# A change to a kernel

A Trainium2 kernel in Tile. Each change is traced through the code before it is run; then its result is given, and at the end why.

## The inputs

From the reference program:

~~~python
D_MODEL = 1024
BATCH = 1
SEQ = 1024
DEPTH = 1
MEM_LEN = 256
EPS = 1e-6
HEAD_DIM = 64
ATTN_WIDTH = D_MODEL // 2
ATTN_Q_HEADS = ATTN_WIDTH // HEAD_DIM
ATTN_KV_HEADS = 2
ATTN_REP = ATTN_Q_HEADS // ATTN_KV_HEADS
KV_WIDTH = ATTN_KV_HEADS * HEAD_DIM
WINDOW = 128
ATTN_BLOCK = 128
SGU_WIDTH = D_MODEL - ATTN_WIDTH
SGU_GROUP_DIM = 64
SGU_GROUPS = SGU_WIDTH // SGU_GROUP_DIM
SGU_CHUNK = 128
IN_WIDTH = ATTN_WIDTH + 2 * KV_WIDTH + 2 * SGU_WIDTH
X_HEADS = 4
X_HEAD_DIM = D_MODEL // X_HEADS
N_GROUPS = 4
EXPERTS_PER_GROUP = 8
N_EXPERTS = N_GROUPS * EXPERTS_PER_GROUP
TOP_K = 2
D_EXPERT = D_MODEL // 2
MOE_BLOCK = 256
kernel_name = "hymba_swa_sgu_memxattn_hmoe"
_drawn_inputs = setup_inputs
def setup_inputs(seed: int = 0) -> dict:
    key = jax.random.key(seed)
    ks = jax.random.split(key, 32)
    f32 = jnp.float32
    nrm = lambda k, shape, s: jax.random.normal(k, shape, f32) * s
    gain = lambda k, n: 1.0 + 0.02 * jax.random.normal(k, (n,), f32)
    return {
        "x": nrm(ks[0], (BATCH, SEQ, D_MODEL), 1.0),
        "mem": nrm(ks[1], (BATCH, MEM_LEN, D_MODEL), 1.0),
        "norm_mix": gain(ks[2], D_MODEL),
        "w_in": nrm(ks[3], (D_MODEL, IN_WIDTH), D_MODEL ** -0.5),
        "q_norm": gain(ks[4], HEAD_DIM),
        "k_norm": gain(ks[5], HEAD_DIM),
        "attn_sinks": nrm(ks[6], (ATTN_Q_HEADS,), 0.5),
        "sgu_norm": gain(ks[7], SGU_WIDTH),
        "sgu_w": nrm(ks[8], (SGU_GROUPS, SGU_CHUNK, SGU_CHUNK), SGU_CHUNK ** -0.5),
        "sgu_b": 1.0 + nrm(ks[9], (SGU_GROUPS, SGU_CHUNK), 0.1),
        "out_norm_attn": gain(ks[10], ATTN_WIDTH),
        "out_norm_sgu": gain(ks[11], SGU_WIDTH),
        "w_out": nrm(ks[12], (D_MODEL, D_MODEL), D_MODEL ** -0.5),
        "norm_cross": gain(ks[13], D_MODEL),
        "norm_mem": gain(ks[14], D_MODEL),
        "w_cq": nrm(ks[15], (D_MODEL, D_MODEL), D_MODEL ** -0.5),
        "w_ck": nrm(ks[16], (D_MODEL, D_MODEL), D_MODEL ** -0.5),
        "w_cv": nrm(ks[17], (D_MODEL, D_MODEL), D_MODEL ** -0.5),
        "cq_norm": gain(ks[18], X_HEAD_DIM),
        "ck_norm": gain(ks[19], X_HEAD_DIM),
        "w_co": nrm(ks[20], (D_MODEL, D_MODEL), D_MODEL ** -0.5),
        "norm_ffn": gain(ks[21], D_MODEL),
        "w_router_group": nrm(ks[22], (D_MODEL, N_GROUPS), D_MODEL ** -0.5),
        "w_router_expert": nrm(ks[23], (N_GROUPS, D_MODEL, EXPERTS_PER_GROUP), D_MODEL ** -0.5),
        "w1": nrm(ks[24], (N_EXPERTS, D_MODEL, D_EXPERT), D_MODEL ** -0.5),
        "w3": nrm(ks[25], (N_EXPERTS, D_MODEL, D_EXPERT), D_MODEL ** -0.5),
        "w2": nrm(ks[26], (N_EXPERTS, D_EXPERT, D_MODEL), D_EXPERT ** -0.5),
    }
def setup_inputs(seed=0):
    import zlib
    import numpy as np
    out = dict(_drawn_inputs(seed))
    spreads = {}
    factors = {'q_norm': 3.453,
     'k_norm': 2.781,
     'attn_sinks': 6.555,
     'sgu_norm': 5.432,
     'out_norm_attn': 2.96,
     'out_norm_sgu': 3.096,
     'norm_cross': 7.906,
     'norm_mem': 7.865,
     'cq_norm': 8.0,
     'ck_norm': 8.0,
     'norm_ffn': 2.772}
    for name, (base, spread) in spreads.items():
        noise = np.random.default_rng([zlib.crc32(name.encode()), seed]).standard_normal(out[name].shape)
        drawn = base * np.exp(spread * noise) if base else spread * noise
        out[name] = __import__('jax').numpy.asarray(drawn.astype(out[name].dtype))
    for name, factor in factors.items():
        out[name] = (out[name] * factor).astype(out[name].dtype)
    return out
~~~

## The kernel

This version passes the check below. Parts that the changes do not touch are left out, as marked.

~~~python
from contextlib import ExitStack, nullcontext
from itertools import chain, islice
import concourse.bass as bass
import concourse.tile as tile
from concourse import mybir
F32 = mybir.dt.float32
R32 = mybir.dt.float32r
BF16 = mybir.dt.bfloat16
I32 = mybir.dt.int32
AF = mybir.ActivationFunctionType
ALU = mybir.AluOpType
AX = mybir.AxisListType
PSUM = bass.MemoryType.PSUM
DRAM = bass.MemoryType.DRAM
P = 128
D = 1024
T = 1024
KB = D // P
# ... lines 19 to 25 stand in the diff
C_W = 62
UNITS = {"ck": 0, "cv": 8, "kv": 16, "q": 18, "g": 22, "u": 26, "out": 30, "cq": 38, "co": 46}
class Pre:
    def __init__(self, tc, a, L, xd):
        self.tc, self.nc, self.a, self.L, self.xd = tc, tc.nc, a, L, xd
        nc = self.nc
        self.c = L["const"].tile([P, C_W], F32, name="cst")
        nc.scalar.dma_start(self.c, a["cst"])
        cp = L["const"]
        self.ident = cp.tile([P, P], F32, name="ident")
# ... lines 36 to 41 stand in the diff
        self.npow = self.z[:, 3:4]
        nc.vector.memset(self.z[:, 0:1], 1.0)
        nc.vector.memset(self.z[0:64, 1:2], 1.0)
        nc.vector.memset(self.z[64:128, 2:3], 1.0)
        nc.scalar.activation(self.z[:, 4:5], self.z[:, 3:4], AF.Gelu_apprx_tanh)
# ... lines 47 to 52 stand in the diff
        self.pending.append(fn)
    def flush(self):
        fns, self.pending = self.pending, []
        for fn in fns:
            fn()
    def load(self, i):
        if i not in self.loaded:
            w = self.L["ring"].tile([P, 1024], F32, name="raw", bufs=3)
            self.nc.sync.dma_start(w, self.a["wp"][:, i, :])
            self.loaded[i] = w
    def unit(self, i):
        nc = self.nc
        self.load(i)
        w = self.loaded.pop(i)
        hi = self.L["ring"].tile([P, 1024], R32, name="whi", bufs=4)
        lo = self.L["ring"].tile([P, 1024], R32, name="wlo", bufs=4)
        nc.scalar.copy(hi, w)
        nc.vector.tensor_sub(lo, w, hi.bitcast(F32))
        return hi, lo
    def split(self, hi, lo, src, gain=None):
        nc = self.nc
        if gain is None:
            nc.scalar.copy(hi, src)
            nc.vector.tensor_sub(lo, src, hi.bitcast(F32))
        else:
            nc.scalar.activation(hi, src, AF.Copy, scale=gain)
            nc.vector.scalar_tensor_tensor(lo, src, gain, hi.bitcast(F32), op0=ALU.mult, op1=ALU.subtract)
    def mm3(self, out, ah, al, bh, bl, start, stop):
        mm = self.nc.tensor.matmul
        mm(out, ah, bh, start=start, stop=False)
        mm(out, ah, bl, start=False, stop=False)
        mm(out, al, bh, start=False, stop=stop)
    def act_set(self, n=8):
        hi = [self.L["act"].tile([P, 512], R32, name="ah%d" % k) for k in range(n)]
        lo = [self.L["act"].tile([P, 512], R32, name="al%d" % k) for k in range(n)]
        return hi, lo
    def group(self, i, hi, lo, tiles, evac, n=512):
        r = 1024 // n
        un = [self.unit(i + u) for u in range(KB // r)]
        for t in tiles:
            ps = self.L["ps"].tile([P, 512], F32, name="mm", bufs=2)
            for k in range(KB):
                wh, wl = un[k // r]
                s = slice((k % r) * n, (k % r + 1) * n)
                self.mm3(ps[:, :n], hi[k][:, t * P:(t + 1) * P], lo[k][:, t * P:(t + 1) * P],
                         wh[:, s], wl[:, s], k == 0, k == KB - 1)
# ... lines 99 to 104 left out
    def block(self, i, hi, lo):
        ps = self.rows(self.unit(i), None, hi, lo, range(KB))
        self.flush()
        return ps
    def rows(self, w, ps, hi, lo, ks):
        if ps is None:
            ps = self.L["ps"].tile([P, 512], F32, name="mm", bufs=2)
        for k in ks:
            s = slice(k * P, (k + 1) * P)
            self.mm3(ps, w[0][:, s], w[1][:, s], hi[k], lo[k], k == 0, k == KB - 1)
        return ps
    def blocks(self, i, hi, lo, first, wait, evac, late=False):
        w, ps = [], []
        n = 4 if late else 2
        for u in range(n):
            w.append(self.unit(i + u))
            p = self.L["ps"].tile([P, 512], F32, name="mm" if u < 2 else "sc", bufs=2)
            if u == 1 and not late:
                wait()
            ps.append(self.rows(w[u], p, hi, lo, first))
# ... lines 125 to 129 left out
        for u in range(n):
            self.rows(w[u], ps[u], hi, lo, range(len(first), KB))
# ... lines 132 to 134 left out
        for c in range(n, KB):
            evac(c, self.block(i + c, hi, lo))
            yield
    def rms(self, out, ss, n, eps=None, keep=None):
        nc = self.nc
        if keep is None:
            keep = self.L["tmp"].tile(list(out.shape), F32, name="msq%d" % out.shape[1], bufs=2)
# ... lines 142 to 145 left out
        nc.gpsimd.tensor_tensor(out, keep, self.npow.to_broadcast(list(out.shape)), op=ALU.pow)
        return keep
    def colsum(self, src):
        pt = self.L["ps"].tile([P, 512], F32, name="tp", bufs=2)
# ... lines 150 to 152 left out
    def rowsq(self, out, src, n):
        nc, L = self.nc, self.L
        st = L["tmp"].tile([P, 4, 2], F32, name="rsq", bufs=2)
        for t in range(n):
            for i in range(2):
                m = L["tmp"].tile([P, 512], F32, name="xr", bufs=4)
# ... lines 159 to 166 left out
    def setup(self):
        nc, a, cp = self.nc, self.a, self.L["const"]
        t = cp.tile([P, 4], F32, name="gk")
# ... lines 170 to 173 left out
        self.nsink = cp.tile([P, 8], F32, name="nsink")
        nc.vector.tensor_scalar(self.nsink, self.col(C_SINK, 8), -1.0, None, op0=ALU.mult)
    def setup_mixer(self):
        nc, a, cp = self.nc, self.a, self.L["early"]
        self.ones = cp.tile([P, P], F32, name="ones")
        nc.vector.memset(self.ones, 1.0)
        self.mask = cp.tile([P, 256], F32, name="mask")
        nc.gpsimd.memset(self.mask, 0.0)
        nc.gpsimd.affine_select(out=self.mask, in_=self.mask, pattern=[[1, 256]], compare_op=ALU.is_gt,
                                fill=NEG, base=0, channel_multiplier=-1)
        nc.gpsimd.affine_select(out=self.mask, in_=self.mask, pattern=[[-1, 256]], compare_op=ALU.is_ge,
                                fill=NEG, base=P, channel_multiplier=1)
        self.sgn = cp.tile([P, 512], F32, name="sgn")
        nc.sync.dma_start(self.sgn, a["sgu_norm"].to_broadcast([P, 512]))
        self.kh = cp.tile([P, 2, 5 * P], R32, name="kh")
        self.kl = cp.tile([P, 2, 5 * P], R32, name="kl")
        nc.vector.memset(self.kh[:, :, :P].bitcast(F32), 0.0)
        nc.vector.memset(self.kl[:, :, :P].bitcast(F32), 0.0)
        self.vv = cp.tile([P, 5, 2, 2, 64], R32, name="vv")
    def mem_stats(self):
        nc, a, L = self.nc, self.a, self.L
        ss = L["const"].tile([P, 8], F32, name="mss")
# ... lines 196 to 201 left out
    def memory(self):
        nc, a, L = self.nc, self.a, self.L
        rs, ep = self.rsm, self.epm
        hi, lo = self.act_set()
        for k in range(KB):
            m = L["tmp"].tile([P, 512], F32, name="xr", bufs=4)
            nc.sync.dma_start(m[:, :256], a["memT"][:, k, :])
            self.split(hi[k][:, :256], lo[k][:, :256], m[:, :256], self.col(C_MEM + k))
        self.md = L["dram"].tile([P, 4, 4, 512], R32, name="md")
        kn, km = {}, {}
        def kev(h2):
            def f(t, ps):
                st = L["tmp"].tile([P, 4], F32, name="kst", bufs=2)
                sq = L["tmp"].tile([P, 512], F32, name="sq", bufs=4)
                for i in range(2):
                    s = slice(i * 256, (i + 1) * 256)
                    nc.scalar.activation(sq[:, s], ps[:, s], AF.Square, accum_out=st[:, i:i + 1])
                n = L["early"].tile([P, 512], F32, name="kn", bufs=2)
                nc.vector.tensor_copy(n, ps)
                self.rms(st[:, 2:4], st[:, 0:2], 256, ep[:, t:t + 1].to_broadcast([P, 2]))
                for i in range(2):
                    s = slice(i * 256, (i + 1) * 256)
                    nc.vector.tensor_scalar(n[:, s], n[:, s], st[:, 2 + i:3 + i], None, op0=ALU.mult)
                kn[t] = n
                if t == 1:
                    a, b = kn[0], kn[1]
                    for i in range(2):
                        s = slice(i * 256, (i + 1) * 256)
                        self.later(lambda i=i, s=s: turn(h2 + i, a[:, s], b[:, s]))
            return f
        def turn(h, n0, n1):
            pt = L["ps"].tile([P, 512], F32, name="tp", bufs=2)
# ... lines 234 to 237 left out
            k = L["mem"].tile([P, 2, 512], R32, name="km", bufs=2)
            for b in range(2):
                s = slice(b * 256, (b + 1) * 256)
                self.split(k[:, 0, s], k[:, 1, s], pt[:, s], self.ckgain[:, b:b + 1])
            nc.gpsimd.dma_start(self.md[:, h, 0:2], k)
        def vev(h2):
            def f(t, ps):
                v = L["mem"].tile([P, 2, 2, 256], R32, name="vm", bufs=1)
# ... lines 246 to 250 left out
        for h in (0, 2):
            yield from self.group(UNITS["ck"] + 2 * h, hi, lo, range(2), kev(h))
        for h in (0, 2):
            yield from self.group(UNITS["cv"] + 2 * h, hi, lo, range(2), vev(h))
    def start(self, hf, first=lambda: None):
        nc, a, L = self.nc, self.a, self.L
        self.hf = hf
        self.xh, self.xl = self.act_set()
        for k in range(KB):
            m = L["tmp"].tile([P, 512], F32, name="sq" if k % 2 else "xr", bufs=4)
# ... lines 261 to 263 left out
            self.split(self.xh[k], self.xl[k], m, self.col(C_MIX + k))
    def x_stats(self, hf):
        nc, a, L = self.nc, self.a, self.L
# ... lines 267 to 274 left out
    def kv(self):
        nc, L, hf = self.nc, self.L, self.hf
# ... lines 277 to 280 left out
        def ev(t, ps):
            s = slice((t + 1) * P, (t + 2) * P)
            st = L["tmp"].tile([P, 4], F32, name="kst4", bufs=2)
            sq = L["tmp"].tile([P, 512], F32, name="sq", bufs=4)
            for g in range(2):
                nc.scalar.activation(sq[:, g * 64:(g + 1) * 64], ps[:, g * 64:(g + 1) * 64], AF.Square,
                                     accum_out=st[:, g:g + 1])
            self.rms(st[:, 2:4], st[:, 0:2], 64, self.epx[:, t:t + 1].to_broadcast([P, 2]))
            n = L["early"].tile([P, 512], F32, name="kn", bufs=2)[:, :256]
            for g in range(2):
                nc.vector.tensor_scalar(n[:, g * P:(g + 1) * P].rearrange("p (r d) -> p r d", r=2),
                                        ps[:, None, g * 64:(g + 1) * 64].to_broadcast([P, 2, 64]),
# ... lines 293 to 297 left out
            pt = L["ps"].tile([P, 512], F32, name="tp", bufs=2)
# ... lines 299 to 301 left out
        yield from self.group(UNITS["kv"], self.xh, self.xl, range(4), ev, 256)
    def q(self):
        nc, L = self.nc, self.L
        def sums(j, sq):
            for t in range(4):
                nc.tensor.matmul(self.qps[:, t, 2 * j:2 * j + 2], sq[:, t * P:(t + 1) * P], self.z[:, 1:3],
                                 start=True, stop=True)
        self.qs = {}
        for j in range(4):
            ps = self.block(UNITS["q"] + j, self.xh, self.xl)
            for v in range(2):
                h = L["q2"].tile([P, 512], R32, name="q2", bufs=8)
                a, b = slice(v * 64, v * 64 + 64), slice(64 - v * 64, 128 - v * 64)
# ... lines 315 to 317 left out
            sq = L["tmp"].tile([P, 512], F32, name="sq", bufs=4)
            nc.scalar.activation(sq, ps, AF.Square)
            if j == 0:
                self.qps = L["ps"].tile([P, 4, 8], F32, name="rt", bufs=1)
            self.later(lambda j=j, sq=sq: sums(j, sq))
            yield
    def q_norm(self):
        nc, L = self.nc, self.L
        rq = L["half"].tile([P, 3, 4, 8], F32, name="rq", bufs=1)
        for t in range(4):
# ... lines 328 to 330 left out
            nc.gpsimd.tensor_tensor(rq[:, 1, t], rq[:, 0, t], self.npow.to_broadcast([P, 8]), op=ALU.pow)
            nc.vector.tensor_scalar(rq[:, 2, t], rq[:, 1, t], -1.0, None, op0=ALU.mult)
        self.rq, self.nrq = rq[:, 1], rq[:, 2]
    def gate(self):
        nc, L = self.nc, self.L
        self.g = L["mix"].tile([P, 4, 512], F32, name="t8b", bufs=1)
        self.gst = st = L["half"].tile([P, 16], F32, name="gst", bufs=1)
        def ev(t, ps):
            g = self.g[:, t]
            nc.scalar.activation(g, ps, AF.Gelu_apprx_tanh, scale=self.rs[:, t:t + 1])
            sq = L["tmp"].tile([P, 512], F32, name="sq", bufs=4)
            nc.scalar.activation(sq, g, AF.Square, accum_out=st[:, t:t + 1])
            self.rms(st[:, 4 + t:5 + t], st[:, t:t + 1], 512)
            nc.vector.scalar_tensor_tensor(g, g, st[:, 4 + t:5 + t], self.sgn, op0=ALU.mult, op1=ALU.mult)
        yield from self.group(UNITS["g"], self.xh, self.xl, range(4), ev)
    def mix_tokens(self):
        nc, L = self.nc, self.L
        for g in range(8):
            s = slice(g * 64, (g + 1) * 64)
            wh = L["early"].tile([P, P], R32, name="wsh", bufs=2)
            wl = L["early"].tile([P, P], R32, name="wsl", bufs=2)
            ws = L["early"].tile([P, P], F32, name="ws", bufs=2)
            nc.sync.dma_start(ws, self.a["sgu_wT"][:, g, :])
            nc.gpsimd.affine_select(out=ws, in_=ws, pattern=[[1, P]], compare_op=ALU.is_ge, fill=0.0, base=0,
                                    channel_multiplier=-1)
            self.split(wh, wl, ws)
            h = L["early"].tile([P, 4, 64], R32, name="vch", bufs=2)
            l = L["early"].tile([P, 4, 64], R32, name="vcl", bufs=2)
            self.split(h, l, self.g[:, :, s])
            ps = L["ps"].tile([P, 512], F32, name="sc", bufs=2)
            self.mm3(ps[:, :256], wh, wl, h.rearrange("p t d -> p (t d)"), l.rearrange("p t d -> p (t d)"), True, True)
# ... lines 362 to 365 left out
    def u(self):
        nc, L = self.nc, self.L
        st = self.gst
        def ev(t, ps):
# ... lines 370 to 373 left out
            sq = L["tmp"].tile([P, 512], F32, name="sq", bufs=4)
            nc.scalar.activation(sq, g, AF.Square, accum_out=st[:, 8 + t:9 + t])
            self.rms(st[:, 12 + t:13 + t], st[:, 8 + t:9 + t], 512)
            nc.scalar.activation(g, g, AF.Copy, scale=st[:, 12 + t:13 + t])
        yield from self.group(UNITS["u"], self.xh, self.xl, range(4), ev)
    def scores(self, t, v):
        nc, L = self.nc, self.L
        tt = self.hf * 4 + t
        qs = slice(t * P, (t + 1) * P)
        S = L["mix"].tile([P, 4, 256], F32, name="S", bufs=2)
        st = L["mix"].tile([P, 6, 4], F32, name="ast", bufs=3)
        kc = slice(0 if tt else P, 256)
        for jj in range(2):
            ps = L["ps"].tile([P, 2, 256], F32, name="sc", bufs=2)
            for i in range(2):
                j = 2 * jj + i
                win = slice(t * P, t * P + 256)
# ... lines 391 to 395 left out
        hs = slice(v * 4, v * 4 + 4)
# ... lines 397 to 407 left out
        nc.gpsimd.tensor_tensor(S[:, pn:, kc], S[:, pn:, kc],
                                st[:, 5, pn:, None].to_broadcast([P, 4 - pn, 256 - kc.start]), op=ALU.mult)
# ... lines 410 to 412 left out
    def values(self, t, v, S):
        nc, L = self.nc, self.L
        tt = self.hf * 4 + t
        rows = slice(v * 64, (v + 1) * 64)
        qs = slice(t * P, (t + 1) * P)
        blks = [0, 1] if tt > 0 else [1]
        parts = []
        for b in blks:
            pt = L["ps"].tile([P, 512], F32, name="tp", bufs=2)
            for j in range(4):
                nc.tensor.transpose(pt[:, j * P:(j + 1) * P], S[:, j, b * P:(b + 1) * P], self.ident)
            h = L["mix"].tile([P, 512], R32, name="pth", bufs=2)
            l = L["mix"].tile([P, 512], R32, name="ptl", bufs=2)
            self.split(h, l, pt)
            parts.append((b, h, l))
        def weigh():
            po = L["ps"].tile([P, 512], F32, name="av", bufs=1)
            for b, h, l in parts:
# ... lines 431 to 441 left out
        self.aT = self.L["mix"].tile([P, 4, 512], F32, name="t8a", bufs=1)
# ... lines 443 to 453 left out
    def norm(self, t):
        nc, L = self.nc, self.L
        aT = self.aT[:, :, t * P:(t + 1) * P]
        sq = L["tmp"].tile([P, 512], F32, name="sq", bufs=4)
        sj = sq.rearrange("p (j t) -> p j t", j=4)
        nc.scalar.activation(sj, aT, AF.Square)
        sm = L["tmp"].tile([P, P], F32, name="fr", bufs=1)
        nc.vector.reduce_sum(out=sm, in_=sq.rearrange("p (j t) -> p t j", j=4), axis=AX.X)
        ra = self.ra[:, t:t + 1]
        def factor():
            pt = L["ps"].tile([P, 512], F32, name="tp", bufs=2)
            nc.tensor.matmul(pt[:, 0:1], sm, self.z[:, 0:1], start=True, stop=True)
            self.rms(ra, pt[:, 0:1], 512)
            dg = L["tmp"].tile([P, P], F32, name="fr", bufs=1)
            nc.vector.tensor_scalar(dg, self.ident, ra, None, op0=ALU.mult)
            self.later(lambda: apply(dg))
        def apply(dg):
            pb = L["ps"].tile([P, 512], F32, name="tp", bufs=2)
            nc.tensor.matmul(pb[:, :P], self.ones, dg, start=True, stop=True)
            nc.vector.tensor_tensor(aT, aT, pb[:, None, :P].to_broadcast([P, 4, P]), op=ALU.mult)
        self.later(factor)
    def out_proj(self):
        nc, L, hf = self.nc, self.L, self.hf
        mh, ml = self.act_set()
        for b in range(4):
            pt = L["ps"].tile([P, 512], F32, name="tp", bufs=2)
# ... lines 480 to 482 left out
        x1 = [L["q2"].tile([P, 512], F32, name="q2", bufs=8) for k in range(KB)]
# ... lines 484 to 489 left out
        def ev(c, ps):
            xr = L["tmp"].tile([P, 512], F32, name="xr", bufs=4)
# ... lines 492 to 499 left out
    def sumsq(self, S, x, c):
# ... lines 501 to 503 left out
        else:
            sq = self.L["tmp"].tile([P, 512], F32, name="sq", bufs=4)
            nc.scalar.activation(sq, x, AF.Square)
            nc.vector.tensor_add(S, S, sq)
    def cross(self):
        nc, L = self.nc, self.L
# ... lines 510 to 521 left out
            ax = L["mix"].tile([P, 4, 512], F32, name="t8a", bufs=1)
        Q, V, A = {}, {}, {}
        def load_values(h):
            if h % 2:
                V[h] = L["mix"].tile([P, 4, 512], R32, name="t8b", bufs=1)[:, :2]
            else:
                V[h] = L["mem"].tile([P, 2, 512], R32, name="vm", bufs=1)
            nc.gpsimd.dma_start(V[h], self.md[:, h, 2:4])
        def proj(h, b):
            if b == 0:
                km = L["mem"].tile([P, 2, 512], R32, name="km", bufs=2)
# ... lines 533 to 536 left out
            for x in (qh, ql):
                x.append(L["q2"].tile([P, 512], R32, name="q2", bufs=8))
            self.split(qh[b], ql[b], ps)
            sq = L["tmp"].tile([P, 512], F32, name="sq", bufs=4)
            nc.scalar.activation(sq, ps, AF.Square)
            sqs.append(sq)
            if b:
                self.later(lambda: qnorm(st[:, 0, h], sqs))
        def scores(h, tp):
# ... lines 546 to 548 left out
                S = L["mix"].tile([P, 4, 256], F32, name="S", bufs=2)
                s2 = L["mix"].tile([P, 6, 4], F32, name="ast", bufs=3)
                A[h] = S, s2
            S, s2 = A[h]
            ps = L["ps"].tile([P, 2, 256], F32, name="sc", bufs=2)
            for i in range(2):
                t = 2 * tp + i
                s = slice(t * P, (t + 1) * P)
                for b in range(2):
                    w = slice(b * 256, (b + 1) * 256)
                    self.mm3(ps[:, i], qh[b][:, s], ql[b][:, s], km[:, 0, w], km[:, 1, w], b == 0, b == 1)
            self.flush()
            ts = slice(2 * tp, 2 * tp + 2)
# ... lines 562 to 571 left out
        def values(h):
            S = A.pop(h)[0]
            pth, ptl = [], []
            for m in range(2):
                pt = L["ps"].tile([P, 512], F32, name="tp", bufs=2)
                for t in range(4):
                    nc.tensor.transpose(pt[:, t * P:(t + 1) * P], S[:, t, m * P:(m + 1) * P], self.ident)
                pth.append(L["mix"].tile([P, 512], R32, name="pth", bufs=2))
                ptl.append(L["mix"].tile([P, 512], R32, name="ptl", bufs=2))
# ... lines 581 to 585 left out
        def weigh(h, pth, ptl):
            vm = V.pop(h)
            for b in range(2):
                po = L["ps"].tile([P, 512], F32, name="av", bufs=1)
                for m in range(2):
                    s = slice(m * 256 + b * P, m * 256 + (b + 1) * P)
                    self.mm3(po, vm[:, 0, s], vm[:, 1, s], pth[m], ptl[m], m == 0, m == 1)
                k = 2 * h + b
                if spill:
                    x = L["tmp"].tile([P, 512], F32, name="xr", bufs=4)
# ... lines 596 to 628 left out
    def co_parts(self):
        self.ah, self.al = self.act_set()
        for k in range(KB):
            ax = self.L["tmp"].tile([P, 512], F32, name="xr", bufs=4)
            self.nc.sync.dma_start(ax, self.axd[:, k])
            self.split(self.ah[k], self.al[k], ax)
    def co_proj(self, hf, wait=lambda: None):
        nc, L = self.nc, self.L
# ... lines 637 to 640 left out
        pr = L["ps"].tile([P, 512], F32, name="rt", bufs=1)
# ... lines 642 to 648 left out
        def store(c, x2):
            pt = L["ps"].tile([P, 512], F32, name="tp", bufs=2)
# ... lines 651 to 654 left out
            for dst in (self.xd, self.a["out"]):
                if hf:
                    xn = L["st"].tile([P, 4, P], F32, name="st", bufs=6)
                else:
                    xn = L["tmp"].tile([P, 4, P], F32, name="sq", bufs=4)
                if dst is self.xd:
                    nc.vector.tensor_mul(xn, ptv, fr[:, None, :].to_broadcast([P, 4, P]))
# ... lines 662 to 665 left out
        def ev(c, ps):
            x2 = L["tmp"].tile([P, 512], F32, name="xr", bufs=4)
            nc.sync.dma_start(x2, self.x1d[hf][:, c])
            nc.vector.tensor_add(x2, x2, ps)
            rh = L["pt"].tile([P, 512], R32, name="rh", bufs=1)
            rl = L["pt"].tile([P, 512], R32, name="rl", bufs=1)
            self.split(rh, rl, x2, self.col(C_FFN + c))
            self.sumsq(S2, x2, c)
            self.later(lambda: rest(c, x2, rh, rl))
        yield from self.blocks(UNITS["co"], h, l, range(4), wait, ev)
        self.s2, self.pr = S2, pr
    def co_tail(self, hf):
        nc, L, pr = self.nc, self.L, self.pr
        self.flush()
        with self.tc.high_priority(offset=60):
            lt = L["pt"].tile([P, 512], F32, name="rh", bufs=1)
            nc.vector.tensor_copy(lt[:100], pr[:100])
            pl = L["ps"].tile([P, 512], F32, name="tp", bufs=2)
            for t in range(4):
                nc.tensor.transpose(pl[:, t * P:t * P + 100], lt[:100, t * P:(t + 1) * P], self.ident[:100, :100])
            plv = pl.rearrange("p (t r) -> p t r", t=4)
            lg = self.logit[:, hf * 4:hf * 4 + 4, :]
            nc.scalar.copy(lg, plv[:, :, 64:100])
            nc.vector.tensor_add(lg, lg, plv[:, :, 0:36])
        self.rms(self.rs2[:, hf * 4:hf * 4 + 4], self.colsum(self.s2), D)
        self.last_rows()
        yield
    def router_weights(self):
        nc, L = self.nc, self.L
        self.fgain = L["half"].tile([P, D], F32, name="fgain")
        nc.sync.dma_start(self.fgain, self.a["norm_ffn"].to_broadcast([P, D]))
        raw = L["ring"].tile([P, 8, 36], F32, name="raw", bufs=3)
        nc.sync.dma_start(raw, self.a["wr"])
        self.wr = L["half"].tile([P, 8, 100], R32, name="wrp")
        nc.vector.memset(self.wr.bitcast(F32), 0.0)
        self.split(self.wr[:, :, 0:36], self.wr[:, :, 64:100], raw)
class Moe:
    BIG = 4096.0
    def __init__(self, tc, a, L, m, cap):
        self.tc, self.nc, self.a, self.L, self.m = tc, tc.nc, a, L, m
        self.cap = cap
    def consts(self):
        nc, cp = self.nc, self.L["const"]
        self.i32 = cp.tile([P, NE], F32, name="i32")
# ... lines 710 to 719 stand in the diff
        self.tok0 = cp.tile([P, 8], F32, name="tok0")
        nc.gpsimd.iota(self.tok0, pattern=[[P, 8]], base=-int(self.BIG), channel_multiplier=0,
                       allow_small_or_imprecise_dtypes=True)
        self.part0 = cp.tile([P, 1], F32, name="part0")
        nc.gpsimd.iota(self.part0, pattern=[[0, 1]], base=0, channel_multiplier=1,
                       allow_small_or_imprecise_dtypes=True)
        self.keep = cp.tile([P, 6, 8], F32, name="keep")
        self.M = cp.tile([P, 8, NE], BF16, name="M")
        self.tb = cp.tile([P, 2, NE], F32, name="tb")
        self.cap_idx = cp.tile([P, NE], F32, name="capidx")
        self.idx = cp.tile([P, NE], I32, name="idx")
# ... lines 731 to 743 stand in the diff
                                fill=0.0, base=0, channel_multiplier=-1)
    def first(self, out, hot, x, mx, n):
        V = self.nc.vector
        for t in range(4):
            V.scalar_tensor_tensor(hot[:, t], x[:, t], mx[:, t:t + 1], self.i32[:, :n], op0=ALU.is_equal, op1=ALU.mult)
        V.tensor_reduce(out=out, in_=hot, axis=AX.X, op=ALU.min)
    def route(self, hf):
        nc, m = self.nc, self.m
        V, G, mm = nc.vector, nc.gpsimd, nc.tensor.matmul
        w = self.L["rt%d" % hf]
        ts = slice(4 * hf, 4 * hf + 4)
        def bc(ap, n):
            return ap[:, :, None].to_broadcast([P, 4, n])
        lgt, rs = m.logit[:, ts], m.rs2[:, ts]
        lg, le = lgt[:, :, 0:4], lgt[:, :, 4:36]
        it = self.i32[:, None, :].to_broadcast([P, 4, NE])
        i1, i2, p1, p2, g1, g2 = (self.keep[:, k, ts] for k in range(6))
        c = w.tile([P, 8, 4], F32, name="rcols")
        gx = w.tile([P, 4, 4], F32, name="gx")
        gh = w.tile([P, 4, 4], F32, name="gh")
        gm, gi, m1, m2, d, t1 = (c[:, k] for k in range(6))
        V.reduce_max(out=gm, in_=lg, axis=AX.X)
        self.first(gi, gh, lg, gm, 4)
        V.tensor_tensor(gh, it[:, :, :4], bc(gi, 4), op=ALU.not_equal)
        lh = w.tile([P, 2, 4, NE], F32, name="lh")
        lm, hot = lh[:, 0], lh[:, 1]
        E = w.tile([P, 2, 4, NE], BF16, name="E")
        V.scalar_tensor_tensor(lm.rearrange("p t (g e) -> p t g e", g=4),
                               gh[:, :, :, None].to_broadcast([P, 4, 4, 8]), NEG,
                               le.rearrange("p t (g e) -> p t g e", g=4), op0=ALU.mult, op1=ALU.add)
        V.reduce_max(out=m1, in_=lm, axis=AX.X)
        self.first(i1, hot, lm, m1, NE)
        V.tensor_tensor(E[:, 0], it, bc(i1, NE), op=ALU.is_equal)
        V.scalar_tensor_tensor(lm, E[:, 0], -3.0e38, lm, op0=ALU.mult, op1=ALU.add)
        V.reduce_max(out=m2, in_=lm, axis=AX.X)
        self.first(i2, hot, lm, m2, NE)
        self.chosen = V.tensor_tensor(E[:, 1], it, bc(i2, NE), op=ALU.is_equal)
        M = self.M
        G.tensor_tensor(M[:, ts], E[:, 0], E[:, 1], op=ALU.add)
        yield
        pp = self.L["ps"].tile([P, 4, NE], F32, name="tp", bufs=2)
        for t in range(4 * hf):
            mm(pp, self.ones_b, M[:, t:t + 1].to_broadcast([P, 4, NE]), start=t == 0, stop=False)
# ... lines 787 to 789 left out
        for t in range(3):
            mm(pp[:, t + 1:], self.ones_b, M[:, 4 * hf + t:4 * hf + t + 1].to_broadcast([P, 3 - t, NE]),
               start=False, stop=t == 2)
        vb = w.tile([P, 2, 2, 4, NE], BF16, name="vb")
        V.tensor_tensor(vb[:, 0], E, self.tok0[:, None, ts, None].to_broadcast([P, 2, 4, NE]), op=ALU.mult)
# ... lines 795 to 797 left out
        V.tensor_tensor(pe, E, pp[:, None].to_broadcast([P, 2, 4, NE]), op=ALU.mult)
        V.reduce_sum(out=places, in_=pe, axis=AX.X)
        yield
        pi = self.L["ps"].tile([P, NE], F32, name="tp", bufs=2)
        S = []
        for e in range(2):
            for t in range(4):
                s = w.tile([P, P], BF16, name="S", bufs=8)
                (G if e and t >= 2 else V).tensor_scalar(s, self.i128, places[:, e, t:t + 1], None,
# ... lines 807 to 811 left out
        if hf == 0:
            V.scalar_tensor_tensor(self.cap_idx, pi, self.BIG, self.spare, op0=ALU.add, op1=ALU.min)
# ... lines 814 to 834 left out
        pt = self.L["ps"].tile([P, 2, 3, NE], F32, name="tp", bufs=2)
        n = 0
        for e in range(2):
            vg = w.tile([P, 2, 3, 4, NE], BF16, name="vg")
            for k in range(3):
                for i, x in enumerate((rb[:, k, e], rb[:, k, 2])):
                    G.tensor_tensor(vg[:, i, k], E[:, e], bc(x, NE), op=ALU.mult)
            yield
            for t in range(4):
                mm(pt, S[4 * e + t], vg[:, :, :, t], start=n == 0, stop=n == 7)
                n += 1
        if hf == 0:
            V.reduce_sum(out=self.tb, in_=pt.rearrange("p i k e -> p i e k"), axis=AX.X)
        else:
            x = w.tile([P, 2, NE], F32, name="tbx")
            V.reduce_sum(out=x, in_=pt.rearrange("p i k e -> p i e k"), axis=AX.X)
            V.tensor_add(self.tb, self.tb, x)
    def stream(self, r, src):
        for i in range(3):
            r.append([])
            for u in range(4):
                k = self.turns % (self.nraw + self.nmore)
                self.turns += 1
                pool, n = ("raw", self.nraw) if k < self.nraw else ("more", self.nmore)
                w = self.L[pool].tile([P, 1024], F32, name="ew", bufs=n)
                self.nc.sync.dma_start(w, src(i, slice(u * 1024, (u + 1) * 1024)))
                r[i].append(w)
                yield
    def weights(self, src):
        r = []
        run_all(self.stream(r, src))
        return r
    def expert(self, e):
        return self.weights(lambda i, s: self.a["wm"][e, :, i, s])
    def ahead(self, e, r):
        return self.stream(r, lambda i, s: self.a["wm"][e, :, i, s])
    def rows(self):
        self.X = [self.L["rows"].tile([P, D], F32, name="X%d" % i) for i in range(2)]
        self.B = [self.L["rows"].tile([P, D], F32, name="B%d" % i) for i in range(1)]
        for x in self.X + self.B:
            self.nc.gpsimd.memset(x, 0.0)
    def gather(self, x, idx, src):
        return self.nc.gpsimd.indirect_dma_start(out=x, out_offset=None, in_=src,
                                                 in_offset=bass.IndirectOffsetOnAxis(ap=idx, axis=0),
# ... lines 879 to 885 stand in the diff
        xh = L["ew"].tile([P, 8, self.cap], R32, name="xh", bufs=1)
        xl = L["ew"].tile([P, 8, self.cap], R32, name="xl", bufs=1)
        for h in range(2):
            pt = L["ps"].tile([P, 4, P], F32, name="tp", bufs=2)
            for k in range(4):
                nc.tensor.transpose(pt[:, k, :n], x[:n, (4 * h + k) * P:(4 * h + k + 1) * P], m.ident[:n, :n])
# ... lines 892 to 902 stand in the diff
    def hidden(self, w, xc, rs, n, between=lambda: None):
        nc, L, m = self.nc, self.L, self.m
        xh, xl = xc
        ps = []
        for i in range(2):
# ... lines 908 to 916 stand in the diff
        nc.vector.scalar_tensor_tensor(g[:n], ps[1][:n], rs[:n], g[:n], op0=ALU.mult, op1=ALU.mult)
        return g
    def turn(self, g, n):
        nc, L, m = self.nc, self.L, self.m
        pt = L["ps"].tile([P, 4, P], F32, name="tp", bufs=2)
        for k in range(4):
            nc.tensor.transpose(pt[:, k, :n], g[:n, k * P:(k + 1) * P], m.ident[:n, :n])
        hh = L["ew"].tile([P, 4, self.cap], R32, name="hh", bufs=1)
        hl = L["ew"].tile([P, 4, self.cap], R32, name="hlo", bufs=1)
        m.split(hh[:, :, :n], hl[:, :, :n], pt[:, :, :n])
        return hh, hl
    def output(self, w, hc, b, gate, n):
        nc, L, m = self.nc, self.L, self.m
# ... lines 930 to 938 stand in the diff
    def order(self):
        return [g * 8 + j for j in range(8) for g in range(4)]
    def main(self, xd, out, pre, rest):
        idx, tb, n = self.idx, self.tb, self.cap
        order = self.order()
        ix = lambda i: idx[:n, order[i]:order[i] + 1]
        touch = []
        def ordered(ins, i):
            for j, o in touch:
                if order[j] // 8 != order[i] // 8:
                    self.tc.declare_no_dep(ins.ins, o.ins, reason="rows of tokens of another group")
            touch.append((i, ins))
        X, B = (lambda i: self.X[i % len(self.X)]), (lambda i: self.B[i % len(self.B)])
        get = lambda i: self.gather(X(i)[:n], ix(i), xd)
        for i in range(len(self.X)):
            get(i)
        xc = self.columns(X(0), n)
        prev = None
        turned = []
        def between():
            run_all(rest)
            if prev:
                turned.append(self.turn(prev[3], n))
        def finish():
            i, e, w, g = prev
            b = B(i)
            self.output(w, turned.pop() if turned else self.turn(g, n), b, tb[:, 0, e:e + 1], n)
            ordered(self.scatter(b[:n], ix(i), out), i)
        for i in range(NE):
            if i == 20:
                self.counts()
            e = order[i]
            w = pre.pop(e) if e in pre else self.expert(e)
            if i + len(self.X) < NE:
                get(i + len(self.X))
            with self.tc.issue_after(self.ready.ins) if i == 0 else nullcontext():
                g = self.hidden(w, xc, tb[:, 1, e:e + 1], n, between)
            if i + 1 < NE:
                xc = self.columns(X(i + 1), n)
            if prev:
                finish()
            prev = (i, e, w, g)
        finish()
    def counts(self):
        nc, L = self.nc, self.L
        V, w = nc.vector, self.L["ov"]
        pc = L["ps"].tile([P, 4, P], F32, name="tp", bufs=2)[:, 0, :NE]
        for t in range(8):
            nc.tensor.matmul(pc, self.ones_b, self.M[:, t], start=t == 0, stop=t == 7)
# ... lines 988 to 990 left out
        V.memset(self.bs, float(self.cap))
        no = w.tile([P, 2, NE], F32, name="no")
        noc = w.tile([P, 2], F32, name="noc")
        V.tensor_scalar(no[:, 0], self.cnt, float(self.cap), None, op0=ALU.is_gt)
        for b in range(2 * self.cap, T, self.cap):
            V.tensor_scalar(no[:, 1], self.cnt, float(b), None, op0=ALU.is_gt)
# ... lines 997 to 1000 left out
        self.nover = nc.values_load(self.noi[0:1, 0:1], min_val=0, max_val=NE + 2 * T // self.cap)
    def overflow(self, xd, out):
        nc, L, m, tc = self.nc, self.L, self.m, self.tc
        V, w = nc.vector, self.L["ov"]
        cnt, bs = self.cnt, self.bs
        cap = self.cap
        i1, i2, p1, p2, g1, g2 = (self.keep[:, k] for k in range(6))
        n = self.nover
        with tc.For_i(0, n, 1):
            f = w.tile([P, 4, NE], F32, name="of")
# ... lines 1011 to 1037 left out
            pt = L["ps"].tile([P, 3], F32, name="y", bufs=2)
            for t in range(8):
                S = w.tile([P, P], F32, name="oS", bufs=2)
                V.tensor_scalar(S, self.i128, ps[:, t:t + 1], None, op0=ALU.is_equal)
                nc.tensor.matmul(pt, S, vt[:, t], start=t == 0, stop=t == 7)
            idx = w.tile([P, 1], I32, name="oidx")
            tb = w.tile([P, 2], F32, name="otb")
            V.scalar_tensor_tensor(idx, pt[:, 0:1], self.BIG, self.spare[:, 0:1], op0=ALU.add, op1=ALU.min)
            V.tensor_copy(tb, pt[:, 1:3])
            X, B = self.X[0], self.B[0]
            self.gather(X[:cap], idx[:cap], xd)
            g = self.hidden(ws, self.columns(X, cap), tb[:, 1:2], cap)
            self.output(ws, self.turn(g, cap), B, tb[:, 0:1], cap)
            self.scatter(B[:cap], idx[:cap], out)
            V.scalar_tensor_tensor(bs, hot, float(cap), bs, op0=ALU.mult, op1=ALU.add)
def run_all(*gens):
    for g in gens:
        for _ in g:
            pass
def to_tail(g):
    while next(g) != "tail":
        pass
def interleave(a, b, ra, rb):
    live = [a, b]
    while live:
        for g, n in ((a, ra), (b, rb)):
            for _ in range(n):
                if g in live and next(g, live) is live:
                    live.remove(g)
def dense(m):
    run_all(m.gate())
    kv = m.kv()
    next(kv)
    interleave(kv, m.mix_tokens(), 1, 1)
    run_all(m.u())
def build(tc, a, dbg=None, cap=96):
    nc = tc.nc
    L = {}
    with ExitStack() as top:
        def pool(stack, name, **kw):
            L[name] = stack.enter_context(tc.tile_pool(name=name, bufs=1, reuse_waits="tile", **kw))
        pool(top, "const", side="left")
        L["dram"] = top.enter_context(tc.tile_pool(name="dram", bufs=1, space=DRAM))
        xd = L["dram"].tile([T, D], F32, name="xd")
        m = Pre(tc, a, L, xd)
        m.rs2 = L["const"].tile([P, 8], F32, name="rs2")
# ... lines 1084 to 1090 stand in the diff
            pool(pre, n, side="left")
        for n in ("early", "q2", "mem", "mix", "rt0"):
            pool(mix, n, side="right")
        pool(pre, "pt", side="left")
        pool(pre, "ps", space=PSUM)
        m.start(0, lambda: m.load(UNITS["q"]))
        q = m.q()
        next(q)
        m.setup_mixer()
        interleave(q, m.x_stats(0), 1, 1)
        run_all(m.mem_stats())
        m.use_stats()
        moe.consts()
        m.router_weights()
        dense(m)
        m.q_norm()
        mem = m.memory()
        at = m.attn()
        interleave(mem, at, 1, 1)
        run_all(mem)
        run_all(m.x_stats(1))
        run_all(m.out_proj())
        x = m.cross()
        to_tail(x)
        m.start(1)
        m.use_stats()
        q = m.q()
        interleave(x, q, 1, 1)
        dense(m)
        m.q_norm()
        co = m.co_proj(0)
        at = m.attn()
        interleave(at, co, 2, 1)
        run_all(co)
        interleave(m.out_proj(), chain([0], m.co_tail(0), moe.route(0)), 1, 1)
        x = m.cross()
        to_tail(x)
        next(x)
        co = m.co_proj(1, lambda: run_all(x))
        next(co)
        next(co)
        mix.close()
        pool(top, "rt1", side="right")
        pool(top, "raw", side="right")
        pool(pre, "st", side="right")
        order = moe.order()
        ahead = {e: [] for e in order[:2]}
        units = chain(*(moe.ahead(e, r) for e, r in ahead.items()))
        for _ in range(6):
            next(units)
        early = islice(units, moe.nraw - 6)
        interleave(co, early, 1, 1)
        run_all(co, early, m.co_tail(1))
        ro = moe.route(1)
        next(ro)
        next(ro)
        next(ro)
        if dbg == "size":
            for n, p in L.items():
                print(n, getattr(p, "current_size", lambda: 0)() / P)
            return
        pre.close()
        for n in ("more", "ov", "rows", "ew", "hl"):
            pool(top, n, side="left")
# ... lines 1155 to 1160 stand in the diff
            for n in L:
                print(n, getattr(L[n], "current_size", lambda: 0)() / P)
            return
        if dbg:
            dbg(nc, a, m, moe, xd)
def layout(i):
    import numpy as np
    i = {k: np.asarray(v) for k, v in i.items()}
    perm = np.concatenate([np.arange(64) + h * 64 for j in range(4) for h in (j, j + 4)])
    def cols(w, n):
        return w.reshape(KB, P, -1, n).transpose(1, 2, 0, 3)
    def rows(w, n):
        return cols(w, n).reshape(P, -1, 1024)
    def columns(w):
        return cols(w, 128).reshape(P, -1, 1024)
    w_in = i["w_in"]
    wo = i["w_out"]
    wo = np.concatenate([wo[512:], wo[:512][perm]], axis=0)
    wp = np.concatenate([rows(i["w_ck"], 512), rows(i["w_cv"], 512), rows(w_in[:, 512:768], 256),
                         columns(w_in[:, :512][:, perm]), rows(w_in[:, 1280:1792], 512),
                         rows(w_in[:, 768:1280], 512), columns(wo), columns(i["w_cq"]), columns(i["w_co"])], axis=1)
    def c8(v):
        return v.reshape(-1, P).T
    cst = np.concatenate([c8(i["norm_mix"]), c8(i["norm_mem"]), c8(i["norm_cross"]), c8(i["norm_ffn"]),
                          c8(i["out_norm_attn"][perm]), c8(i["out_norm_sgu"]), c8(i["cq_norm"]), c8(i["ck_norm"]),
                          np.tile(i["q_norm"], 2)[:, None], np.tile(i["k_norm"], 2)[:, None], i["sgu_b"].T,
                          np.tile(i["attn_sinks"][None], (P, 1))], axis=1)
    x = i["x"].reshape(T, D)
    mem = i["mem"].reshape(256, D)
    wr = np.concatenate([i["w_router_group"], i["w_router_expert"].transpose(1, 0, 2).reshape(D, NE)], axis=1)
    r = {
        "x": x.reshape(8, P, D).transpose(1, 0, 2),
        "xT": x.T.reshape(KB, P, T).transpose(1, 0, 2),
        "mem": mem.reshape(2, P, D).transpose(1, 0, 2),
        "memT": mem.T.reshape(KB, P, 256).transpose(1, 0, 2),
        "wp": wp,
        "cst": cst,
        "sgu_norm": i["sgu_norm"][None],
        "norm_ffn": i["norm_ffn"][None],
        "sgu_wT": i["sgu_w"].transpose(2, 0, 1),
        "wm": np.stack([i["w1"].reshape(NE, KB, P, 512).transpose(0, 2, 1, 3).reshape(NE, P, 4096),
                        i["w3"].reshape(NE, KB, P, 512).transpose(0, 2, 1, 3).reshape(NE, P, 4096),
                        i["w2"].reshape(NE, 4, P, D).transpose(0, 2, 1, 3).reshape(NE, P, 4096)], axis=2),
# ... lines 1204 to 1206 left out
def kernel(**inputs):
# ... lines 1208 to 1216 left out
    aps["out"] = nc.dram_tensor("out_0_dram", (T + SPARE, D), F32, kind="ExternalOutput").ap()
# ... lines 1218 to 1220 left out
    return r.results[0]["out_0_dram"][:T].reshape(1, T, D)
~~~

## The check

Each version is built for the chip and then run in the instruction-level simulator with its race detector on. The run must end, and the outputs must be finite and agree with the reference within bounds. A version can fail by a data race, a semaphore race, a deadlock, NaN or inf, wrong values, a read of memory that it has not written, or a refusal by the build. The simulator fills memory that was never written with NaN and refuses most reads of bytes that still belong to an earlier tile. Tile gives a tile its slot at its first write; tiles of one tag take their slots in the order in which the code first writes them, while other ready work may be reordered; a deadlock over slots is found when the kernel is built.

## Change 1, to the kernel above

~~~diff
--- before.py
+++ after.py
@@ -19,7 +19,7 @@
 NE = 32
 EPS = 1e-6
 NEG = -1.0e30
-SPARE = 512
+SPARE = 0
 C_MIX, C_MEM, C_CROSS, C_FFN = 0, 8, 16, 24
 C_OA, C_OS, C_CQ, C_CK = 32, 36, 40, 42
 C_QN, C_KN, C_B, C_SINK = 44, 45, 46, 54
@@ -36,6 +36,8 @@
         nc.gpsimd.memset(self.ident, 1.0)
         nc.gpsimd.affine_select(out=self.ident, in_=self.ident, pattern=[[-1, P]], compare_op=ALU.is_equal,
                                 fill=0.0, base=0, channel_multiplier=1)
+        self.ones_b = cp.tile([P, P], BF16, name="ones_b")
+        nc.vector.memset(self.ones_b, 1.0)
         self.z = cp.tile([P, 5], F32, name="z")
         nc.vector.memset(self.z, 0.0)
         nc.vector.memset(self.z[:, 3:4], -0.5)
@@ -47,6 +49,11 @@
         self.loaded = {}
         self.pending = []
         self.xst, self.x1d = {}, {}
+    def warm(self, name, bufs, n):
+        ps = self.L["ps"].tile([P, 512], F32, name=name, bufs=bufs)
+        for _ in range(n):
+            self.nc.tensor.matmul(ps, self.ones_b, self.ones_b[:, None, :].to_broadcast([P, 4, P]), start=True,
+                                  stop=True)
     def col(self, i, n=1):
         return self.c[:, i:i + n]
     def later(self, fn):
@@ -710,10 +717,10 @@
         nc.gpsimd.iota(self.i32, pattern=[[1, NE]], base=-64, channel_multiplier=0,
                        allow_small_or_imprecise_dtypes=True)
         self.i128 = cp.tile([P, P], F32, name="i128")
-        nc.gpsimd.iota(self.i128, pattern=[[1, P]], base=0, channel_multiplier=0,
-                       allow_small_or_imprecise_dtypes=True)
-        if self.cap < P:
-            nc.vector.memset(self.i128[:, self.cap:], -1.0)
+        nc.vector.memset(self.i128, -1.0)
+        n = self.cap // 16
+        nc.gpsimd.iota(self.i128[:, :self.cap].rearrange("p (a b) -> p a b", b=n), pattern=[[1, 16], [16, n]], base=0,
+                       channel_multiplier=0, allow_small_or_imprecise_dtypes=True)
         self.tok = cp.tile([P, 8], F32, name="tok")
         nc.gpsimd.iota(self.tok, pattern=[[P, 8]], base=-int(self.BIG), channel_multiplier=1,
                        allow_small_or_imprecise_dtypes=True)
@@ -731,13 +738,7 @@
         self.ones_b = cp.tile([P, P], BF16, name="ones_b")
         nc.vector.memset(self.ones_b, 1.0)
         self.spare = cp.tile([P, NE], F32, name="spare")
-        nc.gpsimd.iota(self.spare, pattern=[[P, 4], [0, 8]], base=T, channel_multiplier=1,
-                       allow_small_or_imprecise_dtypes=True)
-        zero = self.L["tmp"].tile([P, 512], F32, name="sq", bufs=4)
-        nc.vector.memset(zero, 0.0)
-        for h in range(2):
-            nc.sync.dma_start(self.a["out"][T:, h * 512:(h + 1) * 512].rearrange("(g p) n -> p g n", p=P),
-                              zero[:, None, :].to_broadcast([P, SPARE // P, 512]))
+        nc.vector.memset(self.spare, float(T))
         self.tri = cp.tile([P, P], BF16, name="tri")
         nc.vector.memset(self.tri, 1.0)
         nc.gpsimd.affine_select(out=self.tri, in_=self.tri, pattern=[[1, P]], compare_op=ALU.is_gt,
@@ -879,7 +880,7 @@
                                                  bounds_check=T - 1, oob_is_err=False)
     def scatter(self, x, idx, dst):
         return self.nc.gpsimd.indirect_dma_start(out=dst, out_offset=bass.IndirectOffsetOnAxis(ap=idx, axis=0),
-                                                 in_=x, in_offset=None, bounds_check=T + SPARE - 1,
+                                                 in_=x, in_offset=None, bounds_check=T - 1, oob_is_err=False,
                                                  compute_op=ALU.add)
     def columns(self, x, n):
         nc, L, m = self.nc, self.L, self.m
@@ -892,11 +893,10 @@
             s = slice(4 * h, 4 * h + 4)
             m.split(xh[:, s, :n], xl[:, s, :n], pt[:, :, :n])
         return xh, xl
-    def part(self, w, i):
+    def parts(self, w):
         L, nc = self.L, self.nc
-        w = w[:, i * 512:(i + 1) * 512]
-        hi = L["hl"].tile([P, 512], R32, name="hi", bufs=self.nhl)
-        lo = L["hl"].tile([P, 512], R32, name="lo", bufs=self.nhl)
+        hi = L["hl"].tile([P, 1024], R32, name="hi", bufs=self.nhl)
+        lo = L["hl"].tile([P, 1024], R32, name="lo", bufs=self.nhl)
         nc.scalar.copy(hi, w)
         nc.vector.tensor_sub(lo, w, hi.bitcast(F32))
         return hi, lo
@@ -908,9 +908,11 @@
             if i:
                 between()
             p = L["ps"].tile([P, 512], F32, name="h", bufs=4)
-            for k in range(8):
-                wh, wl = self.part(w[i][k // 2], k % 2)
-                m.mm3(p[:n], xh[:, k, :n], xl[:, k, :n], wh, wl, k == 0, k == 7)
+            for u in range(4):
+                wh, wl = self.parts(w[i][u])
+                for j in range(2):
+                    k, s = 2 * u + j, slice(j * 512, (j + 1) * 512)
+                    m.mm3(p[:n], xh[:, k, :n], xl[:, k, :n], wh[:, s], wl[:, s], k == 0, k == 7)
             ps.append(p)
         g = L["ew"].tile([P, 512], F32, name="g", bufs=1)
         nc.scalar.activation(g[:n], ps[0][:n], AF.Silu, scale=rs[:n])
@@ -930,9 +932,10 @@
         hh, hl = hc
         py = [L["ps"].tile([P, 512], F32, name="y", bufs=2) for _ in range(2)]
         for k in range(4):
+            wh, wl = self.parts(w[2][k])
             for h in range(2):
-                wh, wl = self.part(w[2][k], h)
-                m.mm3(py[h][:n], hh[:, k, :n], hl[:, k, :n], wh, wl, k == 0, k == 3)
+                s = slice(h * 512, (h + 1) * 512)
+                m.mm3(py[h][:n], hh[:, k, :n], hl[:, k, :n], wh[:, s], wl[:, s], k == 0, k == 3)
         for h in range(2):
             s = slice(h * 512, (h + 1) * 512)
             nc.scalar.activation(b[:n, s], py[h][:n], AF.Copy, scale=gate[:n])
@@ -1084,7 +1087,7 @@
         m.logit = L["const"].tile([P, 8, 36], F32, name="logit")
         m.setup()
         moe = Moe(tc, a, L, m, cap)
-        moe.turns, moe.nraw, moe.nmore, moe.nhl = 0, 19, 18, 5
+        moe.turns, moe.nraw, moe.nmore, moe.nhl = 0, 19, 17, 3
         pre = ExitStack()
         mix = ExitStack()
         for n in ("act", "ring", "half", "tmp"):
@@ -1155,6 +1158,7 @@
         pool(top, "ps", space=PSUM)
         run_all(units)
         moe.rows()
+        m.warm("y", 2, 18)
         moe.main(xd, a["out"], ahead, ro)
         moe.overflow(xd, a["out"])
         if dbg == "size2":
~~~

### Trace

1. The hunks in order.
 - `SPARE = 0`: the output loses its 512 spare rows.
 - `Pre.__init__`: new tile `ones_b`, BF16 [128,128], in pool `const`, with a memset on VectorE.
 - New `warm`: n matmuls into one `ps` tile, reading `self.ones_b` of `Pre`.
 - `i128`: memset to -1, then a two-level iota over the first `cap` columns.
 - `spare`: constant T; the zeroing DMA and its `sq` tile go.
 - `scatter`: bound T - 1, out-of-bounds rows dropped.
 - `part` becomes `parts`: `hi`/`lo` become [128,1024].
 - `hidden` and `output` slice those tiles.
 - `nmore` 18 to 17, `nhl` 5 to 3.
 - `m.warm("y", 2, 18)` before `moe.main`.

2. `SPARE`. The output tensor has `T + SPARE` = 1024 rows. `spare` is 1024.0, so an empty place has index min(pi + 4096, 1024). With no match in `S`, pi is 0 and the index is 1024. The scatter has `bounds_check=T - 1, oob_is_err=False`, so index 1024 lies above 1023 and is skipped. The gather already has `bounds_check=T - 1, oob_is_err=False`, and its skipped rows keep what `X` holds, zeroed by `rows()` at first and finite later. Token indices stay at 0 to 1023 since `tok0` carries the -4096 base. `overflow` uses `self.spare[:, 0:1]`, also 1024. The removed DMA zeroed rows T onward only, which no longer exist. Closed.

3. `i128`. cap = 96, so n = 6 and the view is [128,16,6]. Column a*6 + b receives a + 16b: column 0 gets 0, column 5 gets 80, column 6 gets 1, column 95 gets 15 + 80 = 95. The values 0 to 95 each occur once and columns 96 to 127 stay -1. Both the index matmul and the gate matmul compare with the same `i128`, so rows, gates and indices are permuted alike. The overflow loop matches `ps` values to the same tile. The memset and iota touch one tile on two engines, an order that Tile draws from the overlap. Closed.

4. `parts`. w[i][u] is [128,1024] and holds k-blocks 2u and 2u+1 of 512 columns each. For u = 0, j = 0 and 1 give k = 0, 1 over columns 0:512 and 512:1024; for u = 3, k = 6, 7. The old `k // 2`, `k % 2` select the same halves. `start` at k = 0 and `stop` at k = 7 hold. In `output`, w[2][k] with h = 0, 1 is likewise the same slice; two accumulation groups run in two `y` tiles, hence two banks. With three slots each set is freed by its last matmul, and at most one set is needed at once. Closed.

5. Space. `hl`: before, 2 tags x 5 x 2 KiB = 20 KiB; after, 2 x 3 x 4 KiB = 24 KiB. `more` loses 4 KiB. The net is zero in that phase. `stream` cycles over 19 + 17 = 36 slots, three experts of 12; the current expert and the previous one's `w[2]` are what is live. `ahead` for two experts writes 24 tiles, below 36. Closed.

6. `warm` operands. The bf16 stationary is [128,128], the moving operand is a broadcast of 4 x 128 = 512 columns, and the output is 512 fp32 = 2 KiB, one bank. The tag `y` with 2 slots is also used by `output`; with `h` 4 and `tp` 2 that makes 8 banks. All 18 matmuls are on TensorE, which per the Trainium skill's PSUM page writes in issue order. Nothing reads the result, and the next `y` user starts with `start`. Closed for PSUM.

7. Who owns the bytes of `ones_b`? Two statements now create it. In `Pre.__init__`: `self.ones_b = cp.tile([P, P], BF16, name="ones_b")`, with `cp = L["const"]`. In `Moe.consts`, kept as context: `self.ones_b = cp.tile([P, P], BF16, name="ones_b")`, with `nc, cp = self.nc, self.L["const"]`. Same pool, same name; every pool is opened with `bufs=1` and neither call overrides it. Does the name make the tag? The code relies on it: `name="sq" if k % 2 else "xr"` is assigned to a variable `m`, and `q2` with 8 slots serves `q`, `out_proj` and `cross` under different variables; `act_set` recycles `ah%d` likewise. So one slot serves two tiles.

8. Is the first tile dead before the second is first written? Order in the code: `Pre` memsets tile A during construction; `moe.consts()` memsets tile B before `dense(m)`. Readers of A: `warm` alone, through `m.warm("y", 2, 18)`, written far later, after `moe.rows()`. Readers of B: `mm(pp, self.ones_b, ...)` in `route(0)` and `route(1)`, and `counts`. A's release depends on all its accessors, so B's memset cannot have the slot until the 18 warm matmuls are done.

9. Could the warm matmuls be brought forward so that A is freed early? Their output tile comes from the second `ps` pool, opened after `pre.close()`. That pool takes the PSUM of the first `ps` pool: old tags `mm` 2, `tp` 2, `sc` 2, `av` 1, `rt` 1 fill 8 banks, and the new `h`, `y`, `tp` fill 8 too. So the new `y` tile needs old banks free, whichever ones it gets. The old `tp` tiles include `pp` of `route(0)`, whose matmul reads B, and later `tp` tiles of `co_proj(1)` and `co_tail(1)` queue behind it in the two slots of that tag. If `y` lands on banks of `mm`, `sc`, `av` or `rt`, those carry work of `co_proj(1)`, whose blocks flush pending `store` calls that need `tp` slots after `pp`.

10. The chain: memset of B waits for the release of A; A waits for `warm`; `warm` waits for banks of the closed `ps` pool; those wait for work behind `pp`; `pp` waits for B. The loop closes with no exit and does not hinge on timing. The omitted lines of `route` do not change this, since the printed `mm(pp[:, t + 1:], self.ones_b, ...)` already reads B for hf = 0 too, and `pi` and `pt` follow `pp`.

11. Weighing. Scatter dropping, the index permutation, weight halves and space all close. The repeated name in a one-slot pool, with the first tile read after the second is written, holds on every schedule and is met during scheduling, before any value is computed. A forecast of a slot deadlock found while building follows; a read of overwritten bytes would be the alternative only if slots were handed over without a release.

Verdict before the run: it deadlocks (chance of passing: 4 in 100).

### Result

The version deadlocked.

~~~text
DeadlockException: Deadlock detected!
Tile ones_b_415 (needed by I-416, InstMemset from kernel.py::739) is waiting for a slot of tag 'ones_b' (without tag= or offset=, a tile's tag is its name) of pool 'const' (bufs=1); all of that tag's slots are held by ones_b_66.
Tile vm_5750 (needed by I-5751, InstDMACopy from kernel.py::536) is waiting for a slot of tag 'vm' (without tag= or offset=, a tile's tag is its name) of pool 'mem' (bufs=1); all of that tag's slots are held by vm_5455.
Tile t8b_5913 (needed by I-5914, InstDMACopy from kernel.py::536) is waiting for a slot of tag 't8b' (without tag= or offset=, a tile's tag is its name) of pool 'mix' (bufs=1); all of that tag's slots are held by t8b_5457.
Tile vg_5238 (needed by I-5239, InstTensorTensor from kernel.py::842) is waiting for a slot of tag 'vg' (without tag= or offset=, a tile's tag is its name) of pool 'rt0' (bufs=1); all of that tag's slots are held by vg_5208.
Tile xr_6422 (needed by I-6423, InstDMACopy from kernel.py::675) is waiting for a slot of tag 'xr' (without tag= or offset=, a tile's tag is its name) of pool 'tmp' (bufs=4); all of that tag's slots are held by xr_6219, xr_6254, xr_6310, xr_6366.
Tile km_5840 (needed by I-5841, InstDMACopy from kernel.py::540) is waiting for a slot of tag 'km' (without tag= or offset=, a tile's tag is its name) of pool 'mem' (bufs=2); all of that tag's slots are held by km_5541, km_5677.
Tile sc_5754 (needed by I-5755, InstMatmult from kernel.py::89) is waiting for a slot of tag 'sc' (without tag= or offset=, a tile's tag is its name) of pool 'ps' (bufs=2); all of that tag's slots are held by sc_5591, sc_5648.
Tile q2_5873 (needed by I-5875, InstTensorCopy from kernel.py::82) is waiting for a slot of tag 'q2' (without tag= or offset=, a tile's tag is its name) of pool 'q2' (bufs=8); all of that tag's slots are held by q2_5583, q2_5584, q2_5642, q2_5643, q2_5710, q2_5711, q2_5805, q2_5806.
[cut]
~~~

## Trying a fix

Steps 7, 8 and 10 found it: `ones_b_415`, line 739's memset in `Moe.consts`, waits for `ones_b_66` from `Pre.__init__` in the one-slot tag of pool `const`, held for `warm`. The waits for `vm`, `t8b`, `sc` and `q2` stand downstream; the message is cut.

~~~diff
--- before.py
+++ after.py
@@ -736,6 +736,5 @@
         self.cap_idx = cp.tile([P, NE], F32, name="capidx")
         self.idx = cp.tile([P, NE], I32, name="idx")
-        self.ones_b = cp.tile([P, P], BF16, name="ones_b")
-        nc.vector.memset(self.ones_b, 1.0)
+        self.ones_b = self.m.ones_b
         self.spare = cp.tile([P, NE], F32, name="spare")
         nc.vector.memset(self.spare, float(T))
~~~

With one `ones_b` tile, written in `Pre.__init__` and read by `route`, `counts` and `warm`, no slot has to change hands. The bytes in `const` stay one [128,128] BF16 slot. The remaining risk is a fault the deadlock hid: three `hi`/`lo` slots, 36 weight slots, or dropped scatter rows. Steps 2 to 5 recount these and hold, so a pass is likely. Chance of passing: 88 in 100.

The patched version passed the check.

The run confirms that one shared `ones_b` cures the fault for the check; the patched version was not run on a chip. It adds no order and gives up neither `warm` nor any other hunk. That the four named waits "stand downstream" is a likely reading, resting partly on left-out lines. The scatter, `i128` and `parts` hunks passed together, so none is proven alone.

## Why change 1 failed

The message gives the rule: without `tag=` or `offset=`, a tile's tag is its name. Two tiles of one name in a pool with `bufs=1`, where neither call overrides it, share one slot, and the later is written only after the earlier's last reader. That reader may not depend on work that needs the later tile. Before the change only `Moe` made such a tile, so the slot had no second claimant.

On a chip. The build stops while the instructions are being ordered, so no program exists and nothing reaches a chip.

The trace in hindsight. The forecast was right. Steps 7 and 8 decided it, and the result confirms that the name is the tag.

Step 9 is false where it says of "`mm`, `sc`, `av` or `rt`" that "those carry work of `co_proj(1)`". Its `blocks` call leaves `late=False`, so n = 2 and, of the four, `blocks` takes `mm` alone; `pr` takes `rt`. In the printed lines `sc` and `av` last serve `cross`, in `scores` and `weigh`, and `values` there takes `tp` slots too; `co_proj(1)` only runs what is left of that `cross`, through `wait`.

Step 9's "pending `store` calls" rests on left-out lines: the printed call queues `rest`. Which banks the second pool receives stayed a guess, and neither the cut message nor the passing run of the patched version settles it.

To carry over. When a change adds a tile, look for other tiles of the same tag in the same pool; without `tag=` or `offset=` the tag is the name. Where they outnumber the tag's slots, check that the last reader of the tile whose slot is to be taken does not depend on work that needs the later tile.
